# A change to a kernel

A Trainium2 kernel in raw Bass. Each change is traced through the code before it is run; then its result is given, and at the end why.

## The inputs

From the reference program:

~~~python
D_MODEL = 2048
BATCH = 1
SEQ = 256
DEPTH = 1
CHUNK = 64
N_MIXERS = 2
N_RWKV = (DEPTH + N_MIXERS - 1) // N_MIXERS
N_MAMBA = DEPTH // N_MIXERS
RWKV_HEAD = 64
RWKV_HEADS = D_MODEL // RWKV_HEAD
LORA_DECAY = 96
LORA_ICLR = 96
LORA_VALUE = 64
LORA_GATE = 256
GN_EPS = 64e-5
SSM_INNER = 2 * D_MODEL
SSM_HEAD = 64
SSM_HEADS = SSM_INNER // SSM_HEAD
SSM_GROUPS = 8
SSM_HPG = SSM_HEADS // SSM_GROUPS
SSM_STATE = 128
SSM_CONV = 4
SSM_BC = SSM_GROUPS * SSM_STATE
SSM_CONV_DIM = SSM_INNER + 2 * SSM_BC
SSM_PROJ = SSM_INNER + SSM_CONV_DIM + SSM_HEADS
FFN_HIDDEN = 5504
FFN_CONV = 3
RMS_EPS = 1e-6
N_MOD = 6
PLE_DIM = 256
ATTN_WIDTH = D_MODEL // 2
CONV_WIDTH = D_MODEL - ATTN_WIDTH
HEAD_DIM = 64
N_Q_HEADS = ATTN_WIDTH // HEAD_DIM
N_KV_HEADS = 4
GQA_GROUP = N_Q_HEADS // N_KV_HEADS
KV_WIDTH = N_KV_HEADS * HEAD_DIM
WINDOW = 128
BLOCK = 128
ROT_DIM = HEAD_DIM // 4
ROPE_THETA = 500000.0
CONV_K = 3
CONV_GROUPS = 16
EPS = 1e-6
NEG_INF = -1e30
def setup_inputs(seed=0):
    out = dict(first_inputs(seed))
    for name, value in second_inputs(seed + 1).items():
        if name != "x":
            out[name + "_2"] = value
    return out
def setup_inputs(seed=0):
    import zlib
    import numpy as np
    out = dict(_drawn_inputs(seed))
    spreads = {}
    factors = {'rwkv_w1': 4.282,
     'rwkv_w2': 4.278,
     'rwkv_a0': 3.441,
     'rwkv_ln_b': 8.0,
     'ffn_conv_b': 8.0,
     'norm_gain_2': 4.23,
     'q_norm_gain_2': 200.0,
     'k_norm_gain_2': 200.0,
     'attn_sinks_2': 64.0,
     'ple_gate_norm_gain_2': 198.5,
     'b_ple_gate_2': 200.0,
     'ple_norm_gain_2': 200.0,
     'w_ple_gate_2': 2.954}
    for name, (base, spread) in spreads.items():
        noise = np.random.default_rng([zlib.crc32(name.encode()), seed]).standard_normal(out[name].shape)
        drawn = base * np.exp(spread * noise) if base else spread * noise
        out[name] = jnp.asarray(drawn.astype(out[name].dtype))
    for name, factor in factors.items():
        out[name] = (out[name] * factor).astype(out[name].dtype)
    return out
~~~

## The kernel

This version passes the check below. Parts that the changes do not touch are left out, as marked.

~~~python
from math import exp
import numpy as np
import concourse.bass as bass
from concourse import mybir
from concourse.alu_op_type import AluOpType as ALU
ACT = mybir.ActivationFunctionType
F32 = mybir.dt.float32
F32R = mybir.dt.float32r
P = 128
T = 256
D = 2048
KT = D // P
HID = 5504
HT = HID // P
CH = 64
NC = T // CH
KB = 1024
OUT_ORDER = [0, 1, 2, 3, 4, 5, 6, 8, 9, 10, 11, 12, 13, 14, 7, 15]
PRM = {}
_n = 0
for _name, _w in (
    ("c", 16), ("nmpre", 16), ("nmpost", 16), ("nfpre", 16), ("nfpost", 16), ("mu", 96), ("a0", 16),
# ... lines 23 to 28 left out
NPRM = _n
CST = {}
# ... lines 31 to 37 left out
NCST = _n
# ... lines 39 to 93 left out
    def __init__(self, fn, waits, step):
        self.fn, self.waits, self.step, self.marked = fn, waits, step, False
        self.sem = self.val = None
class Queue:
    def __init__(self, nc, name):
        self.name, self.ops = name, []
        self.sems = [nc.alloc_semaphore(f"{name}_{i}") for i in range(4)]
    def add(self, fn, waits, step=1):
        flat = []
        stack = list(waits)
        while stack:
            w = stack.pop()
            if w is None:
                continue
            if isinstance(w, (list, tuple)):
                stack.extend(w)
            else:
                w.marked = True
                flat.append(w)
        self.last = op = Op(fn, flat, step)
        self.ops.append(op)
        return op
    def aside(self, fn):
        self.ops.append(Op(fn, [], 0))
    def count(self):
        n = s = 0
        for op in self.ops:
            if op.sem is None and op.marked:
                n += 1
                if n > 16000:
                    n, s = 1, s + 1
                op.sem, op.val = self.sems[s], n
# ... lines 126 to 142 left out
class Dma:
    def __init__(self, nc, name):
        self.sem, self.n = nc.alloc_semaphore(name), 0
    def start(self, q, out, in_, *waits):
        op = q.add(lambda e: e.dma_start(out, in_), waits, 16)
        self.n += 16
        op.sem, op.val, op.marked = self.sem, self.n, True
        return op
class Ring:
    def __init__(self, bufs):
        self.bufs, self.free, self.n = bufs, [[] for _ in bufs], 0
    def take(self):
        i = self.n % len(self.bufs)
        self.n += 1
        w = self.free[i]
        self.free[i] = []
        return self.bufs[i], w, self.free[i]
def interleave(*gens):
    live = list(gens)
    while live:
        for g in list(live):
            try:
                next(g)
            except StopIteration:
                live.remove(g)
def blend(slots, *parts):
    order = []
    for i, (_, n, *span) in enumerate(parts):
        a, b = span or (0, slots)
        order += [(a + (2 * s + 1) * (b - a) // (2 * n), i) for s in range(n)]
    for _, i in sorted(order):
        next(parts[i][0])
    for g, *_ in parts:
        assert next(g, parts) is parts
def drain(g):
    for _ in g:
        pass
def program(nc, d, out=None, stop=None, dbg=None):
    PE, V, S, G, SP = (Queue(nc, n) for n in ("pe", "dve", "act", "pool", "sp"))
    base = (nc.sbuf_base + 63) // 64 * 64
    top = nc.sbuf_usable_end
    def sb(name, shape, kb, dt=F32):
        off = base + int(kb * KB)
        size = 4 * int(np.prod(shape[1:]))
        assert off + size <= top, (name, off + size - top)
        return nc.alloc_sbuf_tensor_at(name, list(shape), dt, offset=off)
    bank = [nc.alloc_psum_tensor(f"bank{i}", [P, 512], F32) for i in range(8)]
    def mm(o, l, r, start, stop_, *w):
        return PE.add(lambda e: e.matmul(o, l, r, start=start, stop=stop_), w)
    def act(o, i, f, *w, bias=0.0, scale=1.0, accum=None):
        if accum is not None:
            return S.add(lambda e: e.activation(o, i, f, bias=bias, scale=scale, accum_out=accum), w)
        if f == ACT.Copy:
            return S.add(lambda e: e.activation(o, i, f, scale=scale), w)
        return S.add(lambda e: e.activation(o, i, f, bias=bias, scale=scale), w)
    def tt(q, o, a, b, op, *w):
        return q.add(lambda e: e.tensor_tensor(o, a, b, op), w)
    def stt(q, o, a, s, b, op0, op1, *w):
        return q.add(lambda e: e.scalar_tensor_tensor(o, a, s, b, op0, op1), w)
    def ts(q, o, a, s1, s2, op0, op1, *w):
        if op1 is None:
            return q.add(lambda e: e.tensor_scalar(o, a, s1, None, op0), w)
        return q.add(lambda e: e.tensor_scalar(o, a, s1, s2, op0, op1), w)
    def copy(q, o, a, *w):
        return q.add(lambda e: e.tensor_copy(o, a), w)
    def pick(o, mask, i, *w):
        return V.add(lambda e: e.copy_predicated(o, mask, i), w)
    def fill(q, o, val, *w):
        return q.add(lambda e: e.memset(o, val), w)
    spot = [0.0]
    def keep(name, shape, dt=F32):
        t = sb(name, shape, spot[0], dt)
        spot[0] += (4 * int(np.prod(shape[1:])) + 31) // 32 * 32 / KB
        return t
# ... lines 217 to 222 left out
    NR, NH, NB = 8, 6, 4
# ... lines 224 to 226 left out
    R0 = spot[0]
    def pc(name, j=0, n=1):
        return prm[:, PRM[name] + j:PRM[name] + j + n]
    def cc(name, n=1, off=0):
        return cst[:, CST[name] + off:CST[name] + off + n]
    IDN, ONE, BON = cc("idn", P), cc("one", P), cc("bon", P)
# ... lines 233 to 236 left out
        def __init__(self):
            self.items, self.ld, self.rel, self.at = [], [], [], 0
            self.hi, self.lo, self.nk, self.end, self.gen = [], [], [], [], []
            self.own, self.q, self.piece, self.delay = [], 0, NB, 0
            self.dma = [Dma(nc, f"dw{i}") for i in range(NR)]
        def plan(self, chunks, mods=()):
            b = [(d["ada"][s_, q, :, i * 512:(i + 1) * 512], (s_, q, i)) for s_, q in mods for i in range(KT)]
            self.items += [x for _, x in sorted([((i + 0.5) / len(chunks), x) for i, x in enumerate(chunks)] +
                                                [((i + 0.5) / len(b), x) for i, x in enumerate(b)], key=lambda y: y[0])]
        def load(self):
            n = len(self.ld)
            if n < min(self.at + NR, len(self.items)) and (n < NR or n - NR < len(self.own) and self.own[n - NR] not in later.live):
                src = self.items[n][0]
                self.ld.append(self.dma[n % NR].start(SP, raw[n % NR][:, :src.shape[1]], src, self.rel[n - NR] if n >= NR else None))
                return True
# ... lines 252 to 285 left out
        def block(self):
            i, q = len(self.end), self.q
            while len(self.hi) < i + NH and self.at < len(self.items):
                self.step()
            later.finish(self.gen[i])
            s_, p = slice(q * P, (q + 1) * P), q * len(self.hi[i]) // self.nk[i]
            return whi[i % NH][:, s_], wlo[i % NH][:, s_], self.hi[i][p], self.lo[i][p]
        def used(self, t):
            while self.load():
                pass
            self.q += 1
            if self.q == self.nk[len(self.end)]:
                self.q = 0
                self.end.append(t)
    def tiles(w, ns, kt):
        return [(w[n][:, k * P:min(k + NB, kt) * P], min(NB, kt - k)) for n in ns for k in range(0, kt, NB)]
    tmod, free, madd = {}, {i: None for i in range(8)}, {"bank": 7, "t": None, "free": None, "gen": None}
    def add_mod(b, td, rel, s_, q, i):
        for _ in range(W.delay):
# ... lines 305 to 316 left out
    def end_mod(s_, q):
        t = madd["t"]
        for _ in range(4):
            yield
        n, c0 = madd["bank"], s_ * 16 + q * 4
        for i in range(4):
            m = mm(bank[n][:, i:i + 1], macc[:, i * P:(i + 1) * P], ONE[:, 0:1], True, True, t, free[n])
        madd["free"] = m
        tmod[s_, q] = free[n] = tt(V, mod[:, c0:c0 + 4], bank[n][:, 0:4], abt[:, c0:c0 + 4], ALU.add, m)
    class Later:
        def __init__(self):
            self.live = []
        def start(self, g):
            self.live.append(g)
            self.go([g])
            return g
        def finish(self, g):
            while g is not None and g in self.live:
                self.go([g])
        def go(self, gens):
            for g in list(gens):
                if g in self.live and next(g, self) is self:
                    self.live.remove(g)
        def tick(self):
            self.go(self.live)
        def flush(self):
            while self.live:
                self.tick()
    later = Later()
    share = [(1, 2)]
    def lo_on_pool(i):
        a, b = share[0]
        return i % b < a
    W = Stream()
    def gemm(ps, free, ks, x2, x1, tx, done, step=2):
# ... lines 352 to 365 left out
    def add_halves(o, ps, t, *w):
        a = act(o, ps[:, 0:T], ACT.Copy, t, *w)
        return tt(V, o, ps[:, T:512], o, ALU.add, a)
    def split_act(o_hi, o_lo, src, t, *w):
        h = act(o_hi, src, ACT.Copy, t, *w)
        l = tt(V, o_lo, src, o_hi, ALU.subtract, h)
        return [h, l]
    class Squares:
        def __init__(self, ring, free, sum_=sacc):
            self.ring, self.t, self.free, self.sum, self.tail = ring, None, free, sum_, None
        def add(self, src, *w, last=False):
            b, fr, end = self.ring.take()
            s = act(b, src, ACT.Square, *w, *fr)
            if last:
                self.tail = b, s
            elif self.t is None:
                self.t = copy(G, self.sum[:], b, s, self.free)
                end.append(self.t)
            else:
                self.t = tt(G, self.sum[:], self.sum[:], b, ALU.add, s, self.t)
                end.append(self.t)
            return s
        def rstd(self, o, ps, *w):
            m = mm(ps, ONE, self.sum[:], True, self.tail is None, self.t, tcst, *w)
            if self.tail is not None:
                m = mm(ps, ONE, self.tail[0], False, True, self.tail[1])
            return m, rsqrt(o, ps, 1.0 / D, "eps6", m)
    rsq = [None]
    def rsqrt(o, src, scale, eps, t, *w):
        a = act(lnt[:], src, ACT.Ln, t, rsq[0], bias=cc(eps), scale=scale)
        rsq[0] = act(o, lnt[:], ACT.Exp, a, *w, scale=-0.5)
        return rsq[0]
    def finish():
        dump = []
        if dbg:
            last = [q.last for q in (PE, V, S, G, SP)]
            for n, ap, _ in dbg:
                dd = Dma(nc, f"dbg_{n}")
                dump.append(dd.start(G if ap.dtype == F32R else SP, out[n], ap, *last))
            SP.add(None, dump)
        for q in (PE, V, S, G, SP):
            q.count()
        with nc.Block() as block:
            block.tensor(PE.emit)
            block.vector(V.emit)
            block.scalar(S.emit)
            block.gpsimd(G.emit)
            block.sync(SP.emit)
    vr = sb("vr", [P, 2, KT, T], R0)
    yhl = sb("yhl", [P, 2, KT, T], R0, F32R)
    xmA = sb("xmA", [P, KT, 512], R0 + 32, F32R)
    xmB = sb("xmB", [P, KT, 512], R0 + 96, F32R)
    Lc = sb("Lc", [P, KT, T], R0 + 64)
    av = sb("av", [P, KT, T], R0 + 80)
    h = sb("h", [P, KT, T + 1], R0 + 128)
    lth = sb("lth", [P, T], R0 + 144.0625)
    lta = sb("lta", [P, T], R0 + 145.0625)
    ltg = sb("ltg", [P, 2, T], R0 + 146.75)
    xn = sb("xn", [P, KT, T], R0 + 64)
    cs = sb("cs", [P, KT, 32], R0 + 94)
    adr = Ring([sb(f"ad{i}", [P, 4, 512], R0 + 96 + 8 * i) for i in range(4)])
    dad = [Dma(nc, f"dad{i}") for i in range(4)]
    adev = Ring([sb(f"adev{i}", [P, 512], R0 + 20 + 2 * i) for i in range(2)])
    lwr = Ring([sb(f"lw{i}", [P, 4, 448], R0 + 80 + 7 * i) for i in range(2)])
    dlw = [Dma(nc, f"dlw{i}") for i in range(2)]
    mxr = Ring([sb(f"mx{i}", [P, 4, T], R0 + 24 + 4 * i) for i in range(2)])
    dx = Dma(nc, "dx")
    tx_ = dx.start(SP, xn[:], d["x"])
    z0 = fill(V, cs[:], 0.0)
    z1 = fill(V, h[:, :, 0:1], 0.0)
    z2 = fill(V, lth[96:97, :], 1.0)
    t = act(sc16[:], pc("c", 0, 16), ACT.Silu, tprm)
    tcs = copy(V, cs[:, :, 0], sc16[:], t, z0)
    tabt = tt(V, abt[:], pc("ada_b", 0, 96), pc("ada_t", 0, 96), ALU.add, tprm)
    tom = ts(V, omka[:], pc("k_a", 0, 16), -1.0, 1.0, ALU.mult, ALU.add, tprm)
    mring, gring = Ring([bank[0]]), Ring([bank[1], bank[3]])
    adcol = [None]
    def load_lora(q):
        lw, lfr, lend = lwr.take()
        lora_w[q] = lw, dlw[q % 2].start(SP, lw[:], d["lora1"][:, q * 1792:(q + 1) * 1792], *lfr), lend
    pieces, adq = [(q, s, p) for q in range(4) for s in (1, 0) for p in range(4)], []
    def load_ada():
        n = len(adq)
        if n == 8:
            while W.load():
                pass
        if n < len(pieces):
            q, s, p = pieces[n]
            buf, fr, end = adr.take()
            adq.append((buf, dad[n % 4].start(SP, buf[:], d["ada"][s, q, :, p * 2048:(p + 1) * 2048], *fr), end))
    for _ in range(4):
        load_ada()
# ... lines 458 to 483 left out
    def modulated(s, q, ev, te, eend):
        for i in range(4):
            m = mm(bank[2][:, i:i + 1], ev[:, i * P:(i + 1) * P], ONE[:, 0:1], True, True, te, tcst, adcol[0])
        eend.append(m)
        c0 = s * 16 + q * 4
        tmod[s, q] = adcol[0] = tt(V, mod[:, c0:c0 + 4], bank[2][:, 0:4], abt[:, c0:c0 + 4], ALU.add, m, tabt)
# ... lines 490 to 494 left out
    LAG, GO, RA = 4, 4, 4
# ... lines 496 to 510 left out
    for j in range(KT):
        sq.add(xn[:, j, :], tx_)
    blend(9, (modulate(0), 9))
    msq, trs = sq.rstd(rs[:], bank[3][:, 0:T])
    tn = [tt(V, xn[:, j, :], xn[:, j, :], rs[:], ALU.mult, trs, sq.t) for j in range(KT)]
    def vector_mix(o, xx, hj, n, j, q, *w):
        return stt(q, o, xx, pc("mu", 16 * n + j), hj, ALU.mult, ALU.add, *w)
    PW, PA_, PG = bank[4][0:96, 0:T], bank[5][0:96, 0:T], (bank[6][:, 0:T], bank[7][:, 0:T])
    th_h, txx, txA, lth_t = [], [], [], {}
    def shifted(j):
        hj, xx = h[:, j, 1:T + 1], xn[:, j, :]
        t = act(hj, xx, ACT.Identity, tn[j], tg_[j // 4], tmod[0, j // 4], bias=mod[:, j:j + 1], scale=gcol[:, j:j + 1])
        th_h.append(t)
        txx.append(tt(G, xx, h[:, j, 0:T], hj, ALU.subtract, t, z1))
        yield
        b, fr, end = wkr.take()
        c = vector_mix(b, xx, hj, 2, j, V, txx[j], *fr)
        yield
        txA.append(split_act(xmA[:, j, 0:T], xmA[:, j, T:512], b, c))
        end.append(txA[-1])
    def lora(q):
        late = None
        for j in range(4 * q, 4 * q + 4):
            mx, mfr, mend = mxr.take()
            b = [vector_mix(mx[:, i, :], xn[:, j, :], h[:, j, 1:T + 1], 3 + i, j, V, txx[j], *mfr) for i in range(3)]
            if late:
                lora_mm(*lora_w[q][0:2], *late)
            late = j, mx, b, mend
            yield
        lora_w[q][2].append(lora_mm(*lora_w[q][0:2], *late))
        yield
    def lora_mm(lw, tl, j, mx, b, mend):
        st, sp, jj = j == 0, j == KT - 1, j % 4
        mm(PW, lw[:, jj, 0:96], mx[:, 0, :], st, sp, tl, b[0])
        mm(PA_, lw[:, jj, 96:192], mx[:, 1, :], st, sp, b[1])
        mm(PG[0], lw[:, jj, 192:320], mx[:, 2, :], st, sp, b[2])
        lth_t["m"] = m = mm(PG[1], lw[:, jj, 320:448], mx[:, 2, :], st, sp)
        mend.append(m)
        return m
    gring.free[1].append(trs)
    madd["free"], madd["bank"] = [tn, msq], 0
    def gemm_tile(j, ks, x2, x1, tx, evac, step=2, tick=2):
        ps, fr, end = gring.take()
        done = []
        for i, _ in enumerate(gemm(ps, fr, ks, x2, x1, tx, done, step)):
            if i % tick == tick - 1:
                later.tick()
            yield
        later.start(evac(j, ps, done[0], end))
# ... lines 560 to 573 left out
    def gemm_phase(ns, kt, x2, x1, tx, evac, step=2):
        for j in ns:
            yield from gemm_tile(j, range(kt), x2, x1, tx, evac, step)
    tv, tr_ = [], []
    def evac_v(j, ps, t, end):
        if len(tv) < KT:
            tv.append(act(vr[:, 0, j, :], ps[:, 0:T], ACT.Copy, t))
        else:
            tv[j] = tt(V, vr[:, 0, j, :], ps[:, 0:T], vr[:, 0, j, :], ALU.add, t, tv[j])
        end.append(tv[j])
        yield
    def values_part(q):
        for n in range(KT):
            yield from gemm_tile(n, range(4 * q, 4 * q + 4), None, lambda k, part: xmA[:, k, part * T:part * T + T], txA, evac_v)
    def evac_r(j, ps, t, end):
        tr_.append(add_halves(vr[:, 1, j, :], ps, t, p1_end, tL, ta_))
        end.append(tr_[-1])
        yield
    now = lambda: [q.last for q in (PE, V, S, G)]
    w2r = Ring([sb(f"w2p{i}", [P, 512], R0 + 20 + 2 * i) for i in range(2)])
    dw2 = [Dma(nc, f"dw2{i}") for i in range(2)]
    sgr = Ring([sb(f"sg{i}", [P, 512], R0 + 24 + 2 * i) for i in range(2)])
    a2r = Ring([sb(f"a2p{i}", [P, 512], R0 + 28 + 2 * i) for i in range(2)])
    da2 = [Dma(nc, f"da2{i}") for i in range(2)]
    xb2, xb1 = (lambda k: xmB[:, k, :]), (lambda k: xmB[:, k, 0:T])
    def first(g, n):
        for _ in range(n):
            yield next(g)
    rest = []
    for q in range(4):
# ... lines 604 to 606 left out
        if q < 3:
            rest = [lora(q), values_part(q)]
            blend(28, (scale, 6), (first(rest[0], 4), 4), (first(rest[1], 28), 28))
    free[0] = mring.free[0]
    p1_end = [now()]
    def part_of(ring, dma, src, rows, c, *w):
        b, fr, end = ring.take()
        return b, dma[c % 2].start(SP, b[0:rows, :], src[:, c * 512:(c + 1) * 512], *fr, *w), end
    w2_ = [part_of(w2r, dw2, d["w2"], 97, c, p1_end) for c in range(2)]
    tL, ta_, a2_ = [], [], []
    def hidden():
# ... lines 618 to 620 left out
        lth_t["a"] = act(lta[0:96, :], PA_, ACT.Copy, m)
        lth_t["g"] = [act(ltg[:, i, :], PG[i], ACT.Sigmoid, m) for i in range(2)]
        a2_.extend(part_of(a2r, da2, d["a2"], 96, c, p1_end) for c in range(2))
        free.update({2: [adcol[0]], 4: [lth_t["w"]], 5: [lth_t["a"]], 6: [lth_t["g"][0]], 7: [lth_t["g"][1]]})
# ... lines 625 to 633 left out
    lasc = nc.dram_tensor("lasc", (KT, P, 2, T), F32).ap()
    dsp = [Dma(nc, f"dsp{i}") for i in range(2)]
    spilled = []
    def spill(c):
        s_ = slice(4 * c, 4 * c + 4)
        for i, (x, tx) in enumerate(((Lc, tL), (av, ta_))):
            spilled.append(dsp[i].start(SP, lasc[s_, :, i, :].rearrange("k p t -> p k t"), x[:, s_, :], tx))
    def decays(c):
        wp, tw, wend = w2_[c]
# ... lines 643 to 662 left out
    def rates(c):
        wp, tw, wend = a2_[c]
        for i in range(4):
            j, n = 4 * c + i, 4 + i % 2
            m = mm(bank[n][:, 0:T], wp[0:96, i * P:(i + 1) * P], lta[0:96, :], True, True, tw, lth_t["a"], free[n])
            free[n] = act(av[:, j, :], bank[n][:, 0:T], ACT.Sigmoid, m, p1_end, bias=pc("a0", j))
            ta_.append(free[n])
            yield
        wend.append(m)
        if c < 2:
            a2_.append(part_of(a2r, da2, d["a2"], 96, c + 2))
    def mixes(n, xm, tx, *free):
        back, mixed, free = [], [], [*free, PE.last]
# ... lines 676 to 688 left out
            yield
    def phase(ns, x2, x1, tx, evac):
        for j in ns:
            yield from gemm_tile(j, range(KT), x2, x1, tx, evac)
    txB2, txA2 = [], []
    def main():
        yield from values_part(3)
        yield from phase(range(RA), xb2, xb1, txB2, evac_r)
    def other():
        yield from lora(3)
        yield from hidden()
    W.delay = 1
    blend(64, (main(), 64), (other(), 40), (mixes(0, xmB, txB2, p1_end), KT + 2, 0, 30), (mixes(1, xmA, txA2), KT + 2, 34, 64))
    ttg = lth_t["g"]
    if dbg is not None:
        dbg[:] = [("vr", vr[:], 0), ("Lc", Lc[:], 0), ("av", av[:], 0), ("xk", xmA[:], 0)]
    if stop == "p2":
        return finish()
    W.piece, W.delay = 2, 2
    spot[0] = R0 + 64
    bkr = Ring([keep(f"bk{i}", [P, NC, 2 * CH]) for i in range(2)])
    arr = Ring([keep(f"ar{i}", [P, NC, 2 * CH]) for i in range(3)])
    atr = Ring([keep(f"at{i}", [P, NC, 2, 2 * CH]) for i in range(2)])
    bnr = Ring([keep(f"bn{i}", [P, NC, 2, CH]) for i in range(2)])
    svr = Ring([keep(f"sv{i}", [P, NC, 2 * CH]) for i in range(2)])
    uur = Ring([keep(f"uu{i}", [P, NC, CH]) for i in range(2)])
    ut, pp = keep("ut", [P, NC, CH]), keep("pp", [P, NC, CH])
    ntr = Ring([keep("nt0", [P, NC, CH])])
    st = [keep(f"st{i}", [P, CH]) for i in range(2)]
    std = keep("std", [P, CH])
    rh = keep("rh", [P, CH])
    assert spot[0] <= R0 + 96
    spot[0] = R0 + 128
    lar = Ring([keep(f"la{i}", [P, 2, T]) for i in range(2)])
    dpr = Ring([keep(f"dp{i}", [P, NC, CH + 1]) for i in range(3)])
    ysr = Ring([keep(f"ys{i}", [P, T]) for i in range(2)])
    kjr = Ring([keep(f"kj{i}", [P, T]) for i in range(2)])
    g2r = Ring([keep(f"g2{i}", [P, 2, P]) for i in range(2)])
    tA = Ring([w[:] for w in wk[0:6]])
    tD = Ring([wk[6][:], keep("wk7", [P, T])[:]])
    ntr = Ring(ntr.bufs + [keep("nt1", [P, NC, CH])])
    elx, elt = keep("elx", [32, 16, 16]), keep("elt", [32, 56])
    zero = keep("zero", [P, 2 * NC * CH // 2])
    assert spot[0] <= R0 + 146.75
    dla = [Dma(nc, f"dla{i}") for i in range(2)]
    dtri = [Dma(nc, f"dtri{i}") for i in range(6)]
    tri_end = [None] * 3
    TRI, SOLVE, DB, RC = (0, 4, 8, 23, 27), 0, (0, 5), (4, 16)
    trit = [nc.dram_tensor(f"tri{i}", (2 * 16640,), F32).ap() for i in range(2)]
    trid = [bass.AP(t.tensor, t.offset, [[4160, 2 * NC], [CH, CH], [1, CH]]) for t in trit]
    trib = [bass.AP(t.tensor, t.offset, [[1040, 32], [CH, 16], [1, 16]]) for t in trit]
    dg2 = [Dma(nc, f"dg2{i}") for i in range(2)]
    ph = (slice(0, CH), slice(CH, P))
    r_end = [q.last for q in (PE, V, S, G)]
    four = lambda ap: ap.rearrange("p (a b) -> p a b", a=NC)
    tzero = fill(V, zero[:], 0.0, r_end)
    tzero = [Dma(nc, f"dzero{h}").start(SP, trid[1][h::2].rearrange("c s t -> s c t"), four(zero[ph[h], :]), tzero) for h in range(2)]
    for b in dpr.bufs:
        tini = fill(V, b[:, :, 0:1], 1.0, r_end)
    S.aside(lambda e: e.preload_act_table_set("natural_log_exp_and_others"))
    for i in range(1, 8):
        free[i] = [free[i], r_end]
    gring = Ring([bank[0], bank[1]])
    for f in gring.free:
        f.append(r_end)
    madd["bank"], share[0] = 2, (1, 1)
    two = lambda ap: ap.unsqueeze(1).to_broadcast([P, 2, ap.shape[1]])
    flat = lambda ap: ap.rearrange("p a b -> p (a b)")
    kbuf, labuf, pair = {}, {}, [dict() for _ in range(KT)]
    tyh = [None] * KT
    def evac_k(j, ps, t, end):
        b, fr, bend = kjr.take()
        a = add_halves(b[:], ps, t, r_end, *fr)
        end.append(a)
        kbuf[j] = b, a, bend
        yield
    def prepare(j):
        R = pair[j]
        (kj, tk, kend), (la, tla, laend) = kbuf[j], labuf[j]
        Lj, aj = la[:, 0, :], la[:, 1, :]
        bk, bkf, R["bk_end"] = bkr.take()
        ar, arf, R["ar_end"] = arr.take()
        dp, dpf, R["dp_end"] = dpr.take()
        R["bk"], R["ar"], R["dp"] = bk, ar, dp
        q, qf, qe = tA.take()
        tq = act(q, kj[:], ACT.Square, tk, *qf, scale=pc("k_k", j))
        tdec = act(dp[:, :, 1:CH + 1], four(Lj), ACT.Exp, tini, tla, *dpf)
        f, ff, fe = tA.take()
        tf = act(f, aj, ACT.Identity, tom, *ff, bias=omka[:, j:j + 1], scale=pc("k_a", j))
# ... lines 778 to 782 left out
        trn = free[2] = ts(V, rn, bank[2][:, 0:T], 1e-24, None, ALU.max, None, m, *rf)
        trd = tt(G, ar[:, :, CH:2 * CH], four(vr[:, 1, j, :]), dp[:, :, 1:CH + 1], ALU.mult, tdec, tr_[j], *arf)
        yield
        t = act(lnt[:], rn, ACT.Ln, trn, rsq[0])
# ... lines 787 to 794 left out
        kend += [tkn, tke]
        tkb = [tt(G, bk[:, :, CH:2 * CH], four(ke), four(f), ALU.mult, tke, *bkf)]
        yield
        tad = stt(V, ar[:, :, 0:CH], four(kn), -1.0, dp[:, :, 0:CH], ALU.mult, ALU.mult, tkn, *arf)
        tkb.append(tt(V, bk[:, :, 0:CH], four(kn), four(aj), ALU.mult, tkn, tae, *bkf))
        kee.append(tkb)
        laend += [tke, tkb]
        fe.append(tkb)
        ne += [tad, tkb]
        yield
        q, qf, qe = tA.take()
        t = stt(V, four(q), ar[:, :, CH:2 * CH], pc("r_k", j), bk[:, :, CH:2 * CH], ALU.mult, ALU.mult, trd, tkb, *qf)
        R["ready"] = [trd, tad, tkb]
        yield
        m = mm(bank[2][:, 0:T], BON, q, True, True, t, free[2])
        qe.append(m)
        free[2] = R["bonus"] = tt(V, vr[:, 1, j, :], bank[2][:, 0:T], vr[:, 0, j, :], ALU.mult, m, trd)
        yield
    def tr(o, i, *w):
        k = i.shape[0]
        idn = IDN if k == P else cc("id2", CH)[ph[i.base_partition() // CH], :]
        return PE.add(lambda e: e.transpose(o, i, idn), w)
    def turn(g, uu, t):
        o, i = flat(ut[:, 2 * g:2 * g + 2, :]), flat(uu[:, 2 * g:2 * g + 2, :])
        return V.add(lambda e: e.transpose(o, i), [t, free.get(("ut", g))])
    def corner(j):
        R = pair[j]
        bk, ar = R["bk"], R["ar"]
        nt, ntf, R["nt_end"] = ntr.take()
        R["nt"] = nt
        B = bank[5]
        for c in range(NC):
            for h in range(2):
                m = mm(B[ph[h], c * CH:(c + 1) * CH], bk[ph[h], c, 0:CH], ar[ph[h], c, 0:CH], True, True, R["ready"], free[5])
        free[5] = R["tn"] = tt(V, nt[:], four(B[:, 0:T]), cc("atm", CH).unsqueeze(1).to_broadcast([P, NC, CH]), ALU.mult, m, *ntf)
        yield
    def invert(j):
        R = pair[j]
        uu, uuf, R["uu_end"] = uur.take()
        R["uu"] = uu
        for s_ in range(32):
            if s_ == TRI[0]:
                t = [dtri[h].start(SP, trid[0][h::2].rearrange("c s t -> s c t"), R["nt"][ph[h], :, :], R["tn"], tri_end[0]) for h in range(2)]
                R["nt_end"] += t
            if s_ == TRI[1]:
                tel = tri_end[0] = dtri[2].start(SP, elx[:], trib[0], t, tri_end[1])
                t = fill(G, flat(elx[:])[:, 0:256:17], 1.0, tel)
            if TRI[2] <= s_ < TRI[2] + 14:
                k = TRI[2] + 14 - s_
                o, x = elt[:, 0:k * (15 - k)].rearrange("p (a b) -> p a b", a=k), elx[:, 0:k, k + 1:16]
                t = tt(V, o, elx[:, 0:k, k:k + 1].to_broadcast([32, k, 15 - k]), elx[:, k:k + 1, k + 1:16].to_broadcast([32, k, 15 - k]), ALU.mult, tel, t)
                if SOLVE:
                    yield
                t = tt(V, x, x, o, ALU.add, t)
            if s_ == TRI[3]:
                t = tri_end[1] = dtri[3].start(SP, trib[1], elx[:], t, tri_end[2])
            if s_ == TRI[4]:
                R["tu"] = tri_end[2] = [dtri[4 + h].start(SP, uu[ph[h], :, :], trid[1][h::2].rearrange("c s t -> s c t"), t, tzero, *uuf) for h in range(2)]
            yield
    def scores(j):
        R = pair[j]
        bk, ar = R["bk"], R["ar"]
        at, atf, R["at_end"] = atr.take()
        bn, bnf, R["bn_end"] = bnr.take()
        sv, svf, R["sv_end"] = svr.take()
        R["at"], R["bn"], R["sv"] = at, bn, sv
        tz = fill(G, sv[ph[0], :, :], 0.0, *svf)
        R["prod"], R["sv_ready"] = [], []
        for g in range(2):
            cs_ = slice(2 * g, 2 * g + 2)
            for c in range(2):
                for h in range(2):
                    mm(bank[3 + h][:, c * P:(c + 1) * P], bk[ph[h], 2 * g + c, :], ar[ph[h], 2 * g + c, :], True, True, R["ready"], free[3 + h])
            for c in range(2):
                m = tr(bank[3 + c][:, T:T + P], bk[:, 2 * g + c, :])
            for h in range(2):
                B = bank[3 + h]
# ... lines 872 to 880 left out
        for o in range(2):
            free[3] = act(sv[ph[1], o::2, :], pv[ph[o], :, :], ACT.Copy, m, svf)
            R["sv_ready"] += [free[3], tz]
        yield
    def double(j):
        R = pair[j]
        uu, nt = R["uu"], R["nt"]
        tn = [R["tn"], R["tn"]]
        tu, tp = [R["tu"], R["tu"]], [None, None]
        tt_ = [turn(g, uu, tu[g]) for g in range(2)]
        def first(g, l):
            B = bank[5 + g]
            for c in range(2):
                for h in range(2):
                    m = mm(B[ph[h], c * CH:(c + 1) * CH], nt[ph[h], 2 * g + c, :], ut[ph[h], 2 * g + c, :], True, True,
                           tn[g], tt_[g], free[5 + g])
            free["ut", g] = m
            if l == 5:
                R["nt_end"].append(m)
            tp[g] = free[5 + g] = act(pp[:, 2 * g:2 * g + 2, :], B[:, 0:P].rearrange("p (a b) -> p a b", a=2), ACT.Copy, m,
                                      free.get(("pp", g)))
        def second(g, l):
            B = bank[5 + g]
            for c in range(2):
                for h in range(2):
                    m = mm(B[ph[h], P + c * CH:P + (c + 1) * CH], pp[ph[h], 2 * g + c, :], uu[ph[h], 2 * g + c, :], True, True,
                           tp[g], tu[g], free[5 + g])
            free["pp", g] = m
            level = cc("lm", CH, (l - 4) * CH).bitcast(mybir.dt.int32)
            tu[g] = free[5 + g] = pick(uu[:, 2 * g:2 * g + 2, :], two(level), B[:, P:2 * P].rearrange("p (a b) -> p a b", a=2), m)
            if l < 5:
                tt_[g] = turn(g, uu, tu[g])
        first(0, 4)
        yield
# ... lines 915 to 926 left out
    def recur(j):
        R = pair[j]
        at, bn, sv, uu, ar, dp = R["at"], R["bn"], R["sv"], R["uu"], R["ar"], R["dp"]
        B = bank[7]
        tst = None
        ys, yf, yend = ysr.take()
        R["ys"], R["ys_end"] = ys, yend
        def outputs(c):
            if c > 0:
                for h in range(2):
                    mm(B[ph[h], T + c * CH:T + (c + 1) * CH], st[c % 2][ph[h], :], ar[ph[h], c, CH:2 * CH], True, False, free[7])
            for h in range(2):
                m = mm(B[ph[h], T + c * CH:T + (c + 1) * CH], sv[:, c, h * CH:(h + 1) * CH], at[:, c, h, CH:2 * CH], c == 0,
                       True, free[7], tsa)
            return m
        my = tsd = None
        for c in range(NC):
            if c > 0:
                my = outputs(c - 1)
                for h in range(2):
                    mm(B[ph[h], 0:CH], ar[ph[h], c, 0:CH], st[c % 2][ph[h], :], True, False, tst, free[7])
            for h in range(2):
                m = mm(B[ph[h], 0:CH], at[:, c, h, 0:CH], sv[:, c, h * CH:(h + 1) * CH], c == 0, True, R["prod"],
                       R["sv_ready"], free[7])
            t = copy(V, rh[:], B[:, 0:CH], m, free.get("rh"))
            yield
            for h in range(2):
                m = mm(B[ph[h], CH:2 * CH], uu[ph[h], c, :], rh[ph[h], :], True, True, t, R["uu_ready"])
            free["rh"] = m
            tsa = free[7] = [(copy(V, sv[ph[0], c, 0:CH], B[ph[0], CH:2 * CH], m, R["sv_ready"])),
                             copy(V, sv[ph[0], c, CH:2 * CH], B[ph[1], CH:2 * CH], m, R["sv_ready"])]
            yield
            if c < NC - 1:
                for h in range(2):
                    m = mm(B[ph[h], 192:256], bn[:, c, h, :], sv[:, c, h * CH:(h + 1) * CH], True, True, tsa)
                dc = dp[:, c, CH:CH + 1]
                if c == 0:
                    tst = ts(V, st[1][:], B[:, 192:256], dc, None, ALU.mult, None, m, free.get("st1"))
                else:
                    tst = stt(V, st[(c + 1) % 2][:], B[:, 192:256], dc, std[:], ALU.mult, ALU.add, m, tsd, my)
                free[7] = tst
                if c < NC - 2:
                    tsd = ts(V, std[:], st[(c + 1) % 2][:], dp[:, c + 1, CH:CH + 1], None, ALU.mult, None, tst)
                yield
        m = outputs(NC - 1)
        free["st1"] = m
        free[7] = R["yready"] = act(ys[:], B[:, T:512], ACT.Copy, m, *yf)
        for e in ("at_end", "bn_end", "sv_end", "uu_end", "ar_end"):
            R[e].append(m)
        R["dp_end"].append(tst)
        yield
    def finish_pair(j):
        R = pair[j]
        ys = R["ys"][:]
        gb, gf, gend = g2r.take()
        tg2 = dg2[j % 2].start(SP, gb[:], d["g2"][j].rearrange("p (a b) -> p a b", a=2), r_end, *gf)
        m = mm(bank[2][:, 0:T], BON, ys, True, True, R["yready"], free[2])
        free[2] = t1 = stt(V, ys, bank[2][:, 0:T], -1.0 / CH, ys, ALU.mult, ALU.add, m)
        yield
        sq_, sf, se = tD.take()
        tq = act(sq_, ys, ACT.Square, t1, *sf)
        yield
        m = mm(bank[2][:, 0:T], BON, sq_, True, True, tq, free[2])
# ... lines 990 to 993 left out
        yn, nf, ne = tD.take()
        t = stt(V, yn, ys, pc("ln_w", j), rg, ALU.mult, ALU.mult, trg, *nf)
        re_.append(t)
        R["ys_end"].append(t)
        t = stt(V, yn, yn, pc("ln_b", j), vr[:, 1, j, :], ALU.add, ALU.add, t, R["bonus"])
        yield
        for i in range(2):
            m = mm(bank[2][:, 0:T], gb[:, i, :], ltg[:, i, :], i == 0, i == 1, tg2, ttg, free[2])
        gend.append(m)
        free[2] = t = tt(V, yn, yn, bank[2][:, 0:T], ALU.mult, m, t)
# ... lines 1004 to 1014 left out
    def evac_o(n, ps, t, end):
        if tyo[n] is None:
            tyo[n] = act(yo[n], ps[:, 0:T], ACT.Copy, t)
        else:
            tyo[n] = tt(V, yo[n], ps[:, 0:T], yo[n], ALU.add, t, tyo[n])
        end.append(tyo[n])
        yield
        if wsum[0] is not None:
            wsum[0].add(yo[n], tyo[n], last=n == KT - 1)
    def project(gs, ns):
        for n in ns:
            yield from gemm_tile(n, [GO * g + k for g in gs for k in range(GO)], None, xo, tyh, evac_o, 2, 1)
    def products(i):
        if i < KT:
            yield from gemm_tile(i, range(KT), xk2, xk1, txA2, evac_k, 2, 1)
        if i < KT - RA:
            yield from gemm_tile(i + RA, range(KT), xb2, xb1, txB2, evac_r, 2, 1)
        else:
            yield from project((0, 1), range(2 * (i - KT + RA), 2 * (i - KT + RA) + 2))
        if i >= KT:
            yield from project((2,), range(4 * (i - KT), 4 * (i - KT) + 4))
    def fetch(j):
        b, fr, end = lar.take()
        labuf[j] = b, dla[j % 2].start(SP, b[:], lasc[j], r_end, spilled, *fr), end
    for i in range(KT + LAG):
        if i < KT:
            fetch(i)
        parts = []
        for lag, f, n, *span in ((3, double, 5, *DB), (3, scores, 3, 0, 3), (3, recur, 12, *RC), (2, invert, 32 + 14 * SOLVE), (4, finish_pair, 6), (1, prepare, 7, 0, 13), (1, corner, 1, 12, 15)):
            if 0 <= i - lag < KT:
                parts.append((f(i - lag), n, *span))
        blend(16, *parts, (products(i), 16))
    later.flush()
    k_end = now()
    xr = sb("xr", [P, KT, T], R0 + 118)
    ssq = sb("ssq", [P, T], R0 + 147)
    tx_ = Dma(nc, "dxr").start(SP, xr[:], d["x"], k_end)
    wkr = Ring([w[:] for w in wk])
    sq = wsum[0] = Squares(wkr, k_end, ssq)
    share[0] = 1, 2
    def gains(g0, gname):
        S.aside(lambda e: e.preload_act_table_set("natural_log_exp_and_others"))
        return tt(V, gcol[:], mod[:, g0:g0 + 16], pc(gname, 0, 16), ALU.mult, list(tmod.values()), now())
    drain(project((3,), range(KT - 1)))
    tg = gains(32, "nmpost")
    drain(project((3,), [KT - 1]))
    later.flush()
    W.piece, W.delay = NB, 0
    if dbg is not None:
        dbg[:] = [("y", yhl[:], 0)]
    if stop == "p3":
        return finish()
    if dbg is not None:
        dbg[:] = [("yov", yov[:], 0), ("mod", mod[:, 0:80], 0)]
    if stop == "p4":
# ... lines 1070 to 1072 left out
        _, trs = sq_in.rstd(rs[:], bank[2][:, 0:T], free[2], madd["free"])
# ... lines 1074 to 1101 left out
    for j in range(KT + 2):
# ... lines 1103 to 1111 left out
        if 1 < j < KT + 1:
            next(begin)
    if dbg is not None:
        dbg[:] = [("x1", xr[:], 0), ("h2", h2[:], 0)]
    if stop == "p5":
# ... lines 1117 to 1123 left out
    for b in upr.bufs:
        tup = fill(V, b[:, 0:2], 0.0, f_end)
    thid = []
    gate = [None]
    def conv3(u, y, w, t):
        a = ts(V, y, u[:, 2:T + 2], w(2), None, ALU.mult, None, *t)
        a = stt(V, y, u[:, 1:T + 1], w(1), y, ALU.mult, ALU.add, a)
        return stt(V, y, u[:, 0:T], w(0), y, ALU.mult, ALU.add, a)
# ... lines 1132 to 1154 left out
    later.flush()
    if dbg is not None:
        dbg[:] = [("hid", hid[:], 0)]
    if stop == "p6":
# ... lines 1159 to 1165 left out
    c2 = sb("c2", [P, NCST2], R0 + 134)
    tc2 = Dma(nc, "dc2").start(SP, c2[:], d["cst2"], g_end)
    pin = sb("pin", [P, 2, T], R0 + 138)
    tpin = Dma(nc, "dpin").start(SP, pin[:], d["p"], g_end)
    wple = [sb(f"wp{i}", [P, 4, 2, P], R0 + (118 - 16 + 4 * i)) for i in range(4)]
    dwp = [Dma(nc, f"dwp{i}") for i in range(4)]
    twp = [dwp[i].start(SP, wple[i][:].rearrange("p a b c -> p (a b c)"), d["wple"][i], g_end) for i in range(4)]
    W.plan([(d["win0"][k], NB) for k in range(KT)])
    segments = [s_ + i for s_ in (4, 44, 12) for i in range(8)] + [s_ + i for i in range(8) for s_ in (28, 36, 20)]
    W.plan(tiles(d["win"], [i - NB for i in segments], KT))
    tfo = []
    def evac_fo(j, ps, t, end):
        tfo.append(add_halves(fo[:, j, :], ps, t, g_end))
        end.append(tfo[-1])
        yield
        sq3.add(fo[:, j, :], tfo[j], last=j == KT - 1)
# ... lines 1182 to 1187 left out
        free[i] = [free[i], z_end]
# ... lines 1189 to 1193 left out
    def embed(j):
        n = 3 + j % 2
        for i in range(2):
            m = mm(bank[n][:, 0:T], wple[j // 4][:, j % 4, i, :], pin[:, i, :], i == 0, i == 1, twp[j // 4], tpin, free[n])
        tev.append(act(ev[:, j, :], bank[n][:, 0:T], ACT.Copy, m, z_end))
        q, qfr, qend = esq.take()
        free[n] = act(q, bank[n][:, 0:T], ACT.Square, m, tev[j], z_end, *qfr)
        esum[0] = copy(G, sae[:], q, free[n], z_end) if j == 0 else tt(G, sae[:], sae[:], q, ALU.add, free[n], esum[0])
        qend.append(esum[0])
# ... lines 1203 to 1207 left out
    for j in range(KT + 2):
        next(more)
        if 0 < j <= KT:
            h_ = act(xg[:, j - 1, 0:T], xr[:, j - 1, :], ACT.Copy, tx2[j - 1], z_end, scale=pc("ng2", j - 1))
# ... lines 1212 to 1217 left out
    free[2] = trs2 = rsqrt(rs2t[:], bank[2][:, T:512], 1.0 / D, "eps6", rsum[0], z_end)
# ... lines 1219 to 1221 left out
    def embedded():
        for j in range(KT):
            yield
            ten.append(stt(V, ev[:, j, :], ev[:, j, :], pc("png", j), rse[:], ALU.mult, ALU.mult, trse, tev[j], esum[0]))
# ... lines 1226 to 1252 left out
    def scaled(ps, t, end, o=None):
        fr, zend = [b2_end], None
        if o is None:
            o, fr, zend = zR.take()
        a = act(o, ps[:, 0:T], ACT.Copy, t, b2_end, *fr)
        a = tt(V, o, ps[:, T:512], o, ALU.add, a)
        end.append(a)
        yield
        return o, tt(V, o, o, rs2t[:], ALU.mult, a, trs2), zend
# ... lines 1262 to 1272 left out
        free[7] = a = rsqrt(rq, bank[7][:, 0:T], 1.0 / 64, "eps6", m, *f2)
# ... lines 1274 to 1286 left out
    def gated(ps, t, end, o, tok, i):
        _, a, _ = yield from scaled(ps, t, end, o)
        yield
        tok[i] = act(o, o, ACT.Silu, a)
# ... lines 1291 to 1304 left out
    def values(ps, t, end, i):
        _, a, _ = yield from scaled(ps, t, end, vz[:, i, :])
        yield
        for b in range(2):
            m = tr(bank[7][:, b * P:(b + 1) * P], vz[:, i, b * P:(b + 1) * P], a, free[7])
        free[7] = act(vn[:, :, i * P:(i + 1) * P], bank[7][:, 0:T].rearrange("p (a b) -> p a b", a=2), ACT.Copy, m, b2_end)
        tvn.append(free[7])
# ... lines 1312 to 1338 left out
    def attend(j):
        kt = j // 4
        E = []
        for hh in range(2):
            B = bank[2 + hh]
# ... lines 1344 to 1374 left out
        for hh in range(2):
            e, eend, p1, p2 = E[hh]
            B = bank[4 + hh]
# ... lines 1378 to 1384 left out
        O = bank[6]
# ... lines 1386 to 1398 left out
    def attention():
        for j in range(8):
            yield from attend(j)
# ... lines 1402 to 1405 left out
    gring.free = four_banks.free[0:2]
    free[5], free[6] = four_banks.free[2:4]
# ... lines 1408 to 1420 left out
    def evac_x(j, ps, t, end):
        b, fr, bend = wkr.take()
        a = act(b, ps[:, 0:T], ACT.Copy, t, i_end, *fr)
        r = tt(V, b, ps[:, T:512], b, ALU.add, a)
        end.append(r)
        yield
        a = tt(V, xr[:, j, :], xr[:, j, :], b, ALU.add, r, tx2)
        bend.append(a)
        tx3.append(a)
        h_ = act(xg2[:, j, 0:T], xr[:, j, :], ACT.Copy, a, i_end, scale=pc("pgg", j))
        txo.append([h_, stt(V, xg2[:, j, T:512], xr[:, j, :], pc("pgg", j), xg2[:, j, 0:T], ALU.mult, ALU.subtract, h_)])
        sq5.add(xr[:, j, :], a, last=j == KT - 1)
# ... lines 1433 to 1454 left out
        o, of, oend = ob[0]
# ... lines 1456 to 1468 left out
def pack(inputs):
    I = {k: np.asarray(v) for k, v in inputs.items()}
# ... lines 1471 to 1477 left out
    def put(n, a):
        prm[:, PRM[n]:PRM[n] + a.shape[1]] = a
# ... lines 1480 to 1490 left out
    put("qg", np.tile(I["q_norm_gain_2"][0], 2)[:, None])
    put("kg", np.tile(I["k_norm_gain_2"][0], 2)[:, None])
    heads = np.array([[0, 4], [1, 5], [2, 6], [3, 7], [8, 12], [9, 13], [10, 14], [11, 15]]).reshape(-1)
    put("sink", np.tile(I["attn_sinks_2"][0][heads][None, :], (P, 1)))
# ... lines 1495 to 1525 left out
def kernel(**inputs):
    import concourse.bacc as _bacc
    from concourse.bass_utils import run_bass_kernel_spmd as _run
    nc = _bacc.Bacc("TRN2", target_bir_lowering=False, num_devices=1)
    arrays = {f"in_{k}": v for k, v in pack(inputs).items()}
    d = {k[3:]: nc.dram_tensor(k, v.shape, F32, kind="ExternalInput").ap() for k, v in arrays.items()}
    d["out"] = nc.dram_tensor("out", (P, KT, T), F32, kind="ExternalOutput").ap()
    program(nc, d)
    r = _run(nc, [arrays], core_ids=[0])
    o = np.asarray(r.results[0]["out"])
    return np.ascontiguousarray(o.transpose(2, 1, 0).reshape(1, T, D))
~~~

## The check

Each version is built for the chip and then run in the instruction-level simulator with its race detector on. The run must end, and the outputs must be finite and agree with the reference within bounds. A version can fail by a data race, a semaphore race, a deadlock, NaN or inf, wrong values, a read of memory that it has not written, or a refusal by the build. The simulator fills memory that was never written with NaN and refuses most reads of bytes that still belong to an earlier tile.

## Change 1, to the kernel above

~~~diff
--- before.py
+++ after.py
@@ -420,7 +420,7 @@
     h = sb("h", [P, KT, T + 1], R0 + 128)
     lth = sb("lth", [P, T], R0 + 144.0625)
     lta = sb("lta", [P, T], R0 + 145.0625)
-    ltg = sb("ltg", [P, 2, T], R0 + 146.75)
+    ltg = sb("ltg", [P, 2, T], R0 + 147.75)
     xn = sb("xn", [P, KT, T], R0 + 64)
     cs = sb("cs", [P, KT, 32], R0 + 94)
     adr = Ring([sb(f"ad{i}", [P, 4, 512], R0 + 96 + 8 * i) for i in range(4)])
@@ -707,11 +707,10 @@
     W.piece, W.delay = 2, 2
     spot[0] = R0 + 64
     bkr = Ring([keep(f"bk{i}", [P, NC, 2 * CH]) for i in range(2)])
-    arr = Ring([keep(f"ar{i}", [P, NC, 2 * CH]) for i in range(3)])
+    arr = Ring([keep(f"ar{i}", [P, NC, 2 * CH]) for i in range(4)])
     atr = Ring([keep(f"at{i}", [P, NC, 2, 2 * CH]) for i in range(2)])
     bnr = Ring([keep(f"bn{i}", [P, NC, 2, CH]) for i in range(2)])
     svr = Ring([keep(f"sv{i}", [P, NC, 2 * CH]) for i in range(2)])
-    uur = Ring([keep(f"uu{i}", [P, NC, CH]) for i in range(2)])
     ut, pp = keep("ut", [P, NC, CH]), keep("pp", [P, NC, CH])
     ntr = Ring([keep("nt0", [P, NC, CH])])
     st = [keep(f"st{i}", [P, CH]) for i in range(2)]
@@ -720,20 +719,20 @@
     assert spot[0] <= R0 + 96
     spot[0] = R0 + 128
     lar = Ring([keep(f"la{i}", [P, 2, T]) for i in range(2)])
-    dpr = Ring([keep(f"dp{i}", [P, NC, CH + 1]) for i in range(3)])
-    ysr = Ring([keep(f"ys{i}", [P, T]) for i in range(2)])
+    dpr = Ring([keep(f"dp{i}", [P, NC, CH + 1]) for i in range(4)])
+    ysr = Ring([keep("ys", [P, T])])
     kjr = Ring([keep(f"kj{i}", [P, T]) for i in range(2)])
     g2r = Ring([keep(f"g2{i}", [P, 2, P]) for i in range(2)])
     tA = Ring([w[:] for w in wk[0:6]])
     tD = Ring([wk[6][:], keep("wk7", [P, T])[:]])
     ntr = Ring(ntr.bufs + [keep("nt1", [P, NC, CH])])
     elx, elt = keep("elx", [32, 16, 16]), keep("elt", [32, 56])
-    zero = keep("zero", [P, 2 * NC * CH // 2])
-    assert spot[0] <= R0 + 146.75
+    uur = Ring([keep(f"uu{i}", [P, NC, CH]) for i in range(3)])
+    assert spot[0] <= R0 + 147.75
     dla = [Dma(nc, f"dla{i}") for i in range(2)]
     dtri = [Dma(nc, f"dtri{i}") for i in range(6)]
     tri_end = [None] * 3
-    TRI, SOLVE, DB, RC = (0, 4, 8, 23, 27), 0, (0, 5), (4, 16)
+    TRI = (0, 5, 10, 25, 29)
     trit = [nc.dram_tensor(f"tri{i}", (2 * 16640,), F32).ap() for i in range(2)]
     trid = [bass.AP(t.tensor, t.offset, [[4160, 2 * NC], [CH, CH], [1, CH]]) for t in trit]
     trib = [bass.AP(t.tensor, t.offset, [[1040, 32], [CH, 16], [1, 16]]) for t in trit]
@@ -741,8 +740,8 @@
     ph = (slice(0, CH), slice(CH, P))
     r_end = [q.last for q in (PE, V, S, G)]
     four = lambda ap: ap.rearrange("p (a b) -> p a b", a=NC)
-    tzero = fill(V, zero[:], 0.0, r_end)
-    tzero = [Dma(nc, f"dzero{h}").start(SP, trid[1][h::2].rearrange("c s t -> s c t"), four(zero[ph[h], :]), tzero) for h in range(2)]
+    tzero = fill(V, ut[:], 0.0, r_end)
+    tzero = [Dma(nc, f"dzero{h}").start(SP, trid[1][h::2].rearrange("c s t -> s c t"), ut[ph[h], :, :], tzero) for h in range(2)]
     for b in dpr.bufs:
         tini = fill(V, b[:, :, 0:1], 1.0, r_end)
     S.aside(lambda e: e.preload_act_table_set("natural_log_exp_and_others"))
@@ -816,7 +815,7 @@
         return PE.add(lambda e: e.transpose(o, i, idn), w)
     def turn(g, uu, t):
         o, i = flat(ut[:, 2 * g:2 * g + 2, :]), flat(uu[:, 2 * g:2 * g + 2, :])
-        return V.add(lambda e: e.transpose(o, i), [t, free.get(("ut", g))])
+        return V.add(lambda e: e.transpose(o, i), [t, free.get(("ut", g)), tzero])
     def corner(j):
         R = pair[j]
         bk, ar = R["bk"], R["ar"]
@@ -843,8 +842,6 @@
                 k = TRI[2] + 14 - s_
                 o, x = elt[:, 0:k * (15 - k)].rearrange("p (a b) -> p a b", a=k), elx[:, 0:k, k + 1:16]
                 t = tt(V, o, elx[:, 0:k, k:k + 1].to_broadcast([32, k, 15 - k]), elx[:, k:k + 1, k + 1:16].to_broadcast([32, k, 15 - k]), ALU.mult, tel, t)
-                if SOLVE:
-                    yield
                 t = tt(V, x, x, o, ALU.add, t)
             if s_ == TRI[3]:
                 t = tri_end[1] = dtri[3].start(SP, trib[1], elx[:], t, tri_end[2])
@@ -1033,17 +1030,27 @@
             yield from project((0, 1), range(2 * (i - KT + RA), 2 * (i - KT + RA) + 2))
         if i >= KT:
             yield from project((2,), range(4 * (i - KT), 4 * (i - KT) + 4))
+    PLAN = ((3, double, 5, 4, 24), (3, scores, 3, 4, 16), (4, recur, 4, 0, 20), (3, recur, 8, 20, 64), (2, invert, 32), (4, finish_pair, 6, 20, 64),
+            (1, prepare, 7, 0, 52), (1, corner, 1, 48, 60))
+    def some(g, n):
+        for _ in range(n):
+            next(g)
+            yield
     def fetch(j):
         b, fr, end = lar.take()
         labuf[j] = b, dla[j % 2].start(SP, b[:], lasc[j], r_end, spilled, *fr), end
+    live = {}
     for i in range(KT + LAG):
         if i < KT:
             fetch(i)
         parts = []
-        for lag, f, n, *span in ((3, double, 5, *DB), (3, scores, 3, 0, 3), (3, recur, 12, *RC), (2, invert, 32 + 14 * SOLVE), (4, finish_pair, 6), (1, prepare, 7, 0, 13), (1, corner, 1, 12, 15)):
-            if 0 <= i - lag < KT:
-                parts.append((f(i - lag), n, *span))
-        blend(16, *parts, (products(i), 16))
+        for lag, f, n, *span in PLAN:
+            j = i - lag
+            if 0 <= j < KT:
+                if (f, j) not in live:
+                    live[f, j] = f(j)
+                parts.append((some(live[f, j], n), n, *span))
+        blend(64, *parts, (products(i), 16))
     later.flush()
     k_end = now()
     xr = sb("xr", [P, KT, T], R0 + 118)
~~~

### Trace

1. Hunks in order.
 - `ltg` moves from R0+146.75 to R0+147.75 (2 KiB, ends R0+149.75).
 - `arr` grows from 3 to 4 buffers; `uur` leaves the R0+64 region.
 - `dpr` grows from 3 to 4, `ysr` shrinks to one buffer, `zero` goes, `uur` returns with 3 buffers at the end of the R0+128 region; the assert moves to 147.75.
 - `TRI` becomes (0, 5, 10, 25, 29); `SOLVE`, `DB`, `RC` go.
 - The zero fill and its two `dzero` DMAs use `ut` in place of `zero`.
 - `turn` gains a wait on `tzero`; the `SOLVE` yield goes.
 - The pair loop uses `PLAN`, `some` and `live`; `recur` is cut into 8 steps and then 4 steps of the next trip; `blend` has 64 slots.

2. Space in the R0+64 region: bk 4, ar 8, at 8, bn 4, sv 4 KiB make 28. Then `ut` takes 28 to 29, `pp` 29 to 30, nt0 30 to 31, st 512 B, std 256 B, rh 256 B, which is exactly 32 KiB. `assert spot[0] <= R0 + 96` holds. So `ut` lies at R0+92 to R0+93.

3. Space in the R0+128 region, in bytes: la 4096; dp is 4*65*4 = 1040, padded to 1056, times 4 = 4224; ys 1024; kj 2048; g2 2048; wk7 1024; nt1 1024; elx 1024; elt 224; uu 3072. The sum is 19808 B = 19.34 KiB, against a limit of 19.75. It fits. `ltg` starts after it, so the last `uu` (to 147.34) misses it. Whether R0+149.75 lies under `top` cannot be formed, because the widths of the parameters and constants are left out.

4. Does `uu` overwrite `lth` (144.06 to 145.06) or `lta` (145.06 to 146.06) too early? The first writer is `dtri[4 + h]`, whose `t` follows `R["tn"]`. That multiplication by `atm` waits for the matmul `m`, which waits on `free[5]`, and `free[i] = [free[i], r_end]` was set for 1 to 7. All engine readers are closed by `r_end`.

5. Who used the bytes at R0+92 to R0+93 before the zero fill? `av` is at R0+80, [P, 16, 256] floats, 1 KiB per j. So `ut` occupies exactly `av[:, 12, :]`. Its writer is `rates` on S, and it has another reader: `spill(3)` with slice 12:16 issues `dsp[i].start(SP, lasc[s_...], x[:, s_, :], tx)` for x = `av`, a DMA reading `av[:, 12:16, :]`.
 The new write is `tzero = fill(V, ut[:], 0.0, r_end)`, and `r_end = [q.last for q in (PE, V, S, G)]`. SP is not in that list, and the last op of those four queues is no DMA completion. The spill waits for `ta_`, which orders the spill after the writer, not the memset after the spill.

6. Does some other wait carry the spill's completion to V before the fill? The ops appended to `spilled` are waited on in the printed lines only by `fetch`: `dla[j % 2].start(SP, b[:], lasc[j], r_end, spilled, *fr)`. The fetches are queued after the fill and are on SP. The other tenants of R0+64 to R0+96 are safe through it: `ar` is written after `tdec`, which waits for `tla`, and `nt0` after `R["ready"]`. `ut` had the same protection, since `turn` follows the solve; the fill now comes before any `tla`.
 Could the four last ops have waited on `dsp` semaphores? `rates` and `evac_r` wait only on `tL`, `ta_` and engine ops. `decays`, `hidden` and `mixes` are partly left out, so a hidden wait there cannot be excluded, but `mixes` would need none: its outputs xmA and xmB lie outside R0+64 to R0+96. The old fill wrote `zero` at R0+144.31 to 145.31, over `lth` and `lta`, which only engines touch; there `r_end` sufficed.
 The Trainium skill's DMA page gives the completion semaphore as the ordering available for a DMA; issue of the spill is no evidence that its read ended. So the memset of `ut` and the spill's read of `av[:, 12, :]` are unordered: a write-after-read race. If the write came first, zeros would reach `lasc` for pair 12 as well.

7. Is the new use of `ut` otherwise ordered? The `dzero` DMAs read `ut[ph[h], :, :]`, [64, 4, 64], matching "s c t", and wait on the fill. Later writes go through `turn`, which now waits on both DMAs. Closed there.

8. Ring lifetimes under `PLAN`. For j = 0: `prepare` runs at i = 1, `recur` at i = 3 (slots 22 onward) and i = 4 (slots 2, 7, 12, 17). `ar` and `dp` are next taken in the same buffer by j = 4 at i = 5, after `R["ar_end"]` and `R["dp_end"]` were appended. `uu` is taken at i = 2 and again by j = 3 at i = 5. `at`, `bn`, `sv` recur with j = 2 at i = 5. All close.

9. One `ys` buffer: recur(1) takes it at i = 4, slot 22, before finish_pair(0) appended to `R["ys_end"]`. Is the wait lost? `take` hands back the same list object, and `*yf` is expanded only at the final `act(ys[:], ...)` at i = 5, when finish_pair(0) has filled it. It closes.

10. Split `recur`: at i = 4 the tail of pair 0 runs in slots 2 to 17, and pair 1 begins at 22, so `st`, `std` and bank 7 keep their order through `free["st1"]` and `free[7]`. `R["uu_ready"]` is read at slot 28, after double's last step at 22. The last trip, i = 19, runs the tail of pair 15 and its finish. `recur` ends with a `yield`, so twelve calls run its whole body; the ends of `double` and `finish_pair` are left out.

11. `TRI`: the products run at s = 10 to 23, and the store at 25 and reload at 29 follow. With k = 14 down to 1, `elt` needs at most 7*8 = 56 floats. Closed.

12. The schedule, rings and regional sums hold. The fault that stands is step 5: `fill(V, ut[:], 0.0, r_end)` over bytes that the spill DMA of `av` still reads, with no semaphore between. It exists in the ordering itself, and the detector should report it at the start of phase 3. Hidden lines or the unseen space limit are the lesser possibilities. The forecast is a data race.

Verdict before the run: it fails with a data race (chance of passing: 13 in 100).

### Result

The version failed with a data race.

~~~text
RaceCondition: Single-core race (core 0)
WRITE(ut_127) without proper synchronization with prior op READ(av_92) that updates dsp1 to 64, but this WRITE only waited on dsp1 >= 32. The prior op is SDMA packets on HWDGE queue of SP (qSPDynamicHW) engines 0,1,2,3,4,5,6,7,8,9,10,11,12,13,14,15 (#181 on engine 0).
Prior Instruction I-29978 :  SP DMACopy out=[dt.float32@lasc_set+786688:[[512, 128], [65536, 4], [1, 256]]] in=[dt.float32@av_92_set+3072:[[4096, 128], [256, 4], [1, 256]]] queue=qSPDynamicHW mode=Copy oob_is_err=True cce_op=AluOpType.bypass single_packet=False ant_dge_precooked=True  update:S[dsp1]+=16
Current Instruction I-15269 : DVE Memset wait:S[pe_0]>=169 out=[dt.float32@ut_127_set:[[256, 128], [1, 256]]] mode=Const constant=0  update:S[dve_0]++1
~~~

## Trying a fix

Steps 5 and 6 found it: `av_92` at offset 3072 is `av[:, 12, :]`, read by the fourth `spill`, which brings `dsp1` to 64. The memset of `ut_127` has only 32 of `dsp1` behind it. `dtri[3]` overwrites `trit[1]` with no wait on `dzero` in its own list.

~~~diff
--- before.py
+++ after.py
@@ -741,5 +741,5 @@
     r_end = [q.last for q in (PE, V, S, G)]
     four = lambda ap: ap.rearrange("p (a b) -> p a b", a=NC)
-    tzero = fill(V, ut[:], 0.0, r_end)
+    tzero = fill(V, ut[:], 0.0, r_end, spilled)
     tzero = [Dma(nc, f"dzero{h}").start(SP, trid[1][h::2].rearrange("c s t -> s c t"), ut[ph[h], :, :], tzero) for h in range(2)]
     for b in dpr.bufs:
@@ -845,5 +845,5 @@
                 t = tt(V, x, x, o, ALU.add, t)
             if s_ == TRI[3]:
-                t = tri_end[1] = dtri[3].start(SP, trib[1], elx[:], t, tri_end[2])
+                t = tri_end[1] = dtri[3].start(SP, trib[1], elx[:], t, tri_end[2], tzero)
             if s_ == TRI[4]:
                 R["tu"] = tri_end[2] = [dtri[4 + h].start(SP, uu[ph[h], :, :], trid[1][h::2].rearrange("c s t -> s c t"), t, tzero, *uuf) for h in range(2)]
~~~

The fill now waits for all completions in `spilled`, including 64 on `dsp1`, so the reads of `av` and `Lc` end first. The spills need only earlier work, so no cycle forms. `dtri[3]` gains a wait on DMAs queued before it. No byte moves. The remaining risk is a second fault in `PLAN` or in the left-out ends of `double` and `finish_pair`; the printed ring lifetimes close, so a pass is likely. Chance of passing: 86 in 100.

The patched version passed the check.

The run confirms that the reported race is gone and that the schedule and layout pass; the patched version was not run on a chip. The wait on `spilled` cures the fault and gives up the overlap of the zero fill with the spills. The added `tzero` in `dtri[3]` was not tested alone: the starting kernel passed without it, so the run does not prove that it was needed. The printed lines show no further place to mend.

## Why change 1 failed

The deciding rule, from the Trainium skill's DMA page, is that only the full completion increment shows that a DMA has finished.

In the passing kernel the fill wrote `zero`, outside `av`, while `ut` was first written by `turn`, late in a chain behind `fetch`, which waits on `spilled`.

A chip could be harmed: nothing holds the Memset back until the copy has read its source, so zeros could land in `lasc` for pair 12 and feed `fetch(12)` (not run).

The trace in hindsight. The forecast was right, and step 5 decided it. One sentence of step 6 is false: `rates` does not wait only on `tL`, `ta_` and engine ops, since its matmul also waits on `tw`, the completion of an SP load of `d["a2"]`; the forecast does not rest on it. Step 5 assumed that `spill(3)` is called, since its callers are not printed, and step 6 left open a wait in left-out lines. The first result settles both: the copy was issued, and the order that existed fell short of its completion. Which lines gave that partial order cannot be told from what is printed. The space limit left open in step 3 is settled by the patched version, which keeps the same layout and passed; its run also bears out the ring and schedule checks of steps 8 to 11.

To carry over. When an early write is moved onto a buffer that reuses an older buffer's bytes, list every earlier reader of those bytes, DMAs included, and check that the write is ordered, directly or through other waits, after each DMA's full completion; a list of the compute queues' last ops does not by itself cover a store issued from SP.
